# A change to a kernel

A Trainium2 kernel in Tile for eight cores. Each change is traced through the code before it is run; then its result is given, and at the end why.

## The inputs

From the reference program:

~~~python
D_MODEL = 1024
BATCH = 1
SEQ = 128
DEPTH = 2
DEC_BATCH = 1
DEC_SEQ = 1024
PAST_LEN = 128
GRID_W = 64
EXPAND = 2
D_INNER = EXPAND * D_MODEL
N_MIXERS = 2
N_FGROUPS = 8
FG_DIM = D_INNER // N_FGROUPS
N_LRU_HEADS = 8
LRU_HEAD_DIM = D_INNER // N_LRU_HEADS
LRU_C = 8.0
CONV_W = 4
CONV_LEFT = 2
EPS = 1e-6
POS_BASE = 10000.0
kernel_name = "hybrid_fnet_rglru_diffusion_step"
_drawn_inputs = setup_float32
def setup_float32(seed: int = 0) -> dict:
    key = jax.random.key(0)
    ks = iter(jax.random.split(key, 40))
    nrm = lambda shape, s: jax.random.normal(next(ks), shape, jnp.float32) * s
    D, DI = D_MODEL, D_INNER
    def lam_init():
        u = jax.random.uniform(next(ks), (2, DI), jnp.float32, 0.9, 0.999)
        p = u ** (1.0 / LRU_C)
        return jnp.log(p) - jnp.log1p(-p)
    return {
        "x_prompt": nrm((BATCH, SEQ, D), 1.0),
        "x_sample": nrm((DEC_BATCH, DEC_SEQ, D), 1.0),
        "state_lru_1": nrm((DEC_BATCH, 2, DI), 0.5),
        "c": nrm((DEC_BATCH, D), 1.0),
        "c_ctx": nrm((D,), 1.0),
        "norm_g_0": 1.0 + nrm((D,), 0.02),
        "w_ada_0": nrm((D, 3 * D), 0.5 * D ** -0.5),
        "b_ada_0": nrm((3 * D,), 0.02),
        "w_in_0": nrm((D, 2 * DI), D ** -0.5),
        "w_fmix_0": nrm((N_FGROUPS, FG_DIM, FG_DIM), FG_DIM ** -0.5),
        "b_fmix_0": nrm((DI,), 0.02),
        "w_out_0": nrm((DI, D), DI ** -0.5),
        "norm_g_1": 1.0 + nrm((D,), 0.02),
        "w_ada_1": nrm((D, 3 * D), 0.5 * D ** -0.5),
        "b_ada_1": nrm((3 * D,), 0.02),
        "w_in_1": nrm((D, 2 * DI), D ** -0.5),
        "conv_w_1": nrm((CONV_W, DI), CONV_W ** -0.5),
        "conv_b_1": nrm((DI,), 0.02),
        "w_rgate_1": nrm((2, N_LRU_HEADS, LRU_HEAD_DIM, LRU_HEAD_DIM), LRU_HEAD_DIM ** -0.5),
        "b_rgate_1": nrm((2, DI), 0.02),
        "w_igate_1": nrm((2, N_LRU_HEADS, LRU_HEAD_DIM, LRU_HEAD_DIM), LRU_HEAD_DIM ** -0.5),
        "b_igate_1": nrm((2, DI), 0.02),
        "lam_1": lam_init(),
        "w_out_1": nrm((DI, D), DI ** -0.5),
        "final_g": 1.0 + nrm((D,), 0.02),
    }
def setup_float32(seed=0):
    import zlib
    import numpy as np
    out = dict(_drawn_inputs(seed))
    spreads = {}
    factors = {'state_lru_1': 3.401,
     'norm_g_0': 8.0,
     'b_ada_0': 4.91,
     'b_fmix_0': 8.0,
     'norm_g_1': 3.249,
     'b_rgate_1': 8.0,
     'b_igate_1': 7.177,
     'final_g': 2.837}
    for name, (base, spread) in spreads.items():
        noise = np.random.default_rng([zlib.crc32(name.encode()), seed]).standard_normal(out[name].shape)
        drawn = base * np.exp(spread * noise) if base else spread * noise
        out[name] = __import__('jax').numpy.asarray(drawn.astype(out[name].dtype))
    for name, factor in factors.items():
        out[name] = (out[name] * factor).astype(out[name].dtype)
    return out
def setup_inputs():
    return {k: jnp.asarray(v).astype(jnp.bfloat16) for k, v in setup_float32(0).items()}
~~~

## The kernel

This version passes the check below.

~~~python
import numpy as np
import ml_dtypes
from contextlib import ExitStack
import concourse.bass as bass
import concourse.tile as tile
from concourse import mybir
from concourse.kernels.custom_comms.operand import get_peer_info
from concourse.libnrt import ArmIdentity
BF = mybir.dt.bfloat16
F32 = mybir.dt.float32
ACT = mybir.ActivationFunctionType
ALU = mybir.AluOpType
RG = [list(range(8))]
C8 = ("core_a", "core_b", "hbm")
EPS = 1e-6
def input_shard_spec():
    return {
        "x_prompt": (None, C8, None),
        "x_sample": (None, C8, None),
        "state_lru_1": (None, None, C8),
        "w_ada_0": (None, C8),
        "b_ada_0": (C8,),
        "w_ada_1": (None, C8),
        "b_ada_1": (C8,),
        "w_fmix_0": (C8, None, None),
        "b_fmix_0": (C8,),
        "conv_w_1": (None, C8),
        "conv_b_1": (C8,),
        "w_rgate_1": (None, C8, None, None),
        "b_rgate_1": (None, C8),
        "w_igate_1": (None, C8, None, None),
        "b_igate_1": (None, C8),
        "lam_1": (None, C8),
    }
def _tables():
    bf = ml_dtypes.bfloat16
    n, d = 1024, 1024
    q = d // 4
    omega = 1.0 / (10000.0 ** (np.arange(q, dtype=np.float32) / np.float32(q)))
    t = np.arange(n)
    er = (t // 64)[:, None].astype(np.float32) * omega
    ec = (t % 64)[:, None].astype(np.float32) * omega
    pos = np.concatenate([np.sin(er), np.cos(er), np.sin(ec), np.cos(ec)], -1).astype(bf)
    s = np.arange(256)[:, None].astype(np.int64)
    kc = np.concatenate([np.arange(0, 512, 2), np.arange(1, 512, 2), [512]])[None, :]
    ks = np.concatenate([np.arange(0, 512, 2), np.arange(1, 512, 2)])[None, :]
    cs = np.concatenate([np.cos(2 * np.pi * (s * kc % 1024) / 1024), np.sin(2 * np.pi * (s * ks % 1024) / 1024)], 1) / 32.0
    c = np.arange(256)[:, None] * np.arange(256)[None, :] % 256
    chan = np.concatenate([np.cos(2 * np.pi * c / 256), np.sin(2 * np.pi * c / 256)], 1) / 16.0
    p = np.arange(128)[:, None] * np.arange(128)[None, :] % 128
    pr = np.concatenate([np.cos(2 * np.pi * p / 128), -np.sin(2 * np.pi * p / 128)], 1) / np.sqrt(128.0)
    alt = np.ones((1, 256))
    alt[0, 1::2] = -1
    alt /= 32.0
    return dict(
        pos=pos, cs=cs.astype(bf), chan=chan.astype(bf), pr=pr.astype(bf), alt=alt.astype(bf),
        idb=np.eye(128).astype(bf), idf=np.eye(128).astype(np.float32),
        ones=np.ones((128, 128)).astype(bf),
    )
def _arms():
    arms = [ArmIdentity(k, n=512) for k in range(512)]
    return {(a.node_id_4, a.logical): a for a in arms}
def kernel(tc, ins, outs):
    nc = tc.nc
    T = {k: nc.inline_tensor(v, name="tab_" + k) for k, v in _tables().items()}
    dep = mybir.DependencyInfo(mybir.DependencyClass.Sync, mybir.DependencyReason.DATA)
    ET = mybir.EngineType
    with ExitStack() as top:
        sb = top.enter_context(tc.sbuf_pool(name="sb", bufs=1))
        wb = top.enter_context(tc.sbuf_pool(name="wb", bufs=2))
        PP = {}
        pstack = top.enter_context(ExitStack())
        def psum_phase(n, **bufs):
            pstack.close()
            PP.clear()
            for k, b in bufs.items():
                PP[k] = pstack.enter_context(tc.psum_pool(name=f"{k}{n}", bufs=b, reuse_waits="tile"))
        psum_phase(0, bk=8)
        l0 = ExitStack()
        cur = [l0.enter_context(tc.sbuf_pool(name="l0", bufs=1)), l0.enter_context(tc.sbuf_pool(name="w0", bufs=2))]
        def big():
            return PP["big"].tile([128, 1536], F32, name="big")
        def bank(dt=F32):
            return PP["bk"].tile([128, 512 if dt == F32 else 1024], dt, name="bk")
        def banks(n=3):
            return [bank() for _ in range(n)]
        def S(shape, dt, name):
            return sb.tile(shape, dt, name=name)
        def L(shape, dt, name):
            return cur[0].tile(shape, dt, name=name)
        def W(shape, dt, name, **kw):
            return cur[1].tile(shape, dt, name=name, **kw)
        def off(c):
            return 512 * (c // 3) + 144 * (c % 3)
        BANKS = ((0, 3), (3, 3), (6, 2))
        mall = [S([128, 24, 2], F32, f"mall{i}") for i in range(2)]
        HC = ((0, 1), (1, 2), (2, 4), (4, 6), (6, 8))
        hall = [L([128, 8, c1 - c0, 144], BF, f"hall{c0}") for c0, c1 in HC]
        y0a = [L([128, 8, 144], BF, f"y0a{t}") for t in range(2)]
        es = top.enter_context(ExitStack())
        cc = es.enter_context(tc.collective(replica_groups=RG, shared_outs=[x[:] for x in (*mall, *hall, *y0a)], sems=9))
        sems = list(cc.sems)
        top.enter_context(tc.manual_schedule(engines={ET.PE, ET.Activation, ET.DVE, ET.SP, ET.Pool}))
        def xchg(dst, src, gather):
            sem = sems.pop(0)
            if gather:
                kw = dict(repeat="R p f -> S p R f")
            else:
                kw = dict(rearrange="R p S f -> S p R f")
            inc = cc.remote_dma_broadcast_einops(dst, src, remote_sem=sem, **kw)
            cc.wait_inc(sem, inc, acquire=[dst])
            return cc.last_trigger
        def after(d, t):
            tc.add_manual_dep(d.ins, t.ins.name, dep, reason="order")
            return d
        V_ = nc.vector
        A_ = nc.scalar
        mm = nc.tensor.matmul
        ld = nc.sync.dma_start
        def r128(ap):
            return ap.rearrange("(a p) -> a p", p=128)
        def kp(ap):
            return ap.rearrange("(k p) n -> p k n", p=128)
        prA = S([16, 128], BF, "prA")
        prA2 = S([11, 128], BF, "prA2")
        prB = S([13, 128], BF, "prB")
        prC = S([26, 128], BF, "prC")
        idb = S([128, 128], BF, "idb")
        xs = L([128, 1024], BF, "xs")
        xp = L([16, 1024], BF, "xp")
        pos = L([128, 1024], BF, "pos")
        wada = [L([128, 8, 384], BF, f"wada{i}") for i in range(2)]
        for r0, ap in ((0, r128(ins["c"][0, :])), (8, r128(ins["c_ctx"][:]))):
            A_.dma_start(prA[r0:r0 + ap.shape[0], :], ap)
        A_.dma_start(idb[:], T["idb"][:, :])
        A_.dma_start(xp[:], ins["x_prompt"][0, :, :])
        nc.gpsimd.dma_start(prA2[0:3, :], r128(ins["b_ada_0"][:]))
        nc.gpsimd.dma_start(prA2[3:11, :], r128(ins["norm_g_0"][:]))
        ld(xs[:], ins["x_sample"][0, :, :])
        pid = nc.sync.partition_id()
        ld(pos[:], T["pos"][bass.ds(pid * 128, 128), :])
        ld(wada[0][:], kp(ins["w_ada_0"][:, :]))
        w0 = kp(ins["w_in_0"][:, :])
        wu0 = L([128, 8, 256], BF, "wu0")
        wz0 = L([128, 8, 256], BF, "wz0")
        ld(wu0[:], w0[:, :, bass.ds(pid * 256, 256)])
        wfm = L([128, 2, 256], BF, "wfm")
        ld(wfm[:], kp(ins["w_fmix_0"][0, :, :]))
        chan = L([128, 2, 512], BF, "chan")
        ld(chan[:], kp(T["chan"][:, :]))
        def memset(shape, dt, name, v):
            t = S(shape, dt, name)
            nc.gpsimd.memset(t[:], v)
            return t
        epst = memset([128, 1], F32, "epst", EPS)
        ss = S([128, 3], F32, "ss")
        ones = memset([128, 128], BF, "ones", 1.0)
        def preload(name):
            A_.preload_act_table_set(name)
        preload("natural_log_exp_and_others")
        idf = S([128, 128], F32, "idf")
        onesf = memset([128, 128], F32, "onesf", 1.0)
        V_.tensor_copy(idf[:], idb[:])
        def transp_rows(src, n, name):
            ps = bank(BF)
            nc.tensor.transpose(ps[:, 0:n], src[0:n, :], idb[0:n, 0:n])
            o = S([128, n], F32, name)
            V_.tensor_copy(o[:], ps[:, 0:n])
            return o
        junk = L([128, 1024], BF, "junk")
        xpos = L([128, 1024], F32, "xpos")
        pA = transp_rows(prA, 16, "pA")
        cm = S([128, 16], F32, "cm")
        V_.tensor_scalar(cm[:], pA[:], -80.0, None, ALU.max)
        A_.activation(cm[:], cm[:], ACT.Exp, scale=-1.0)
        A_.activation(junk[0:16, :], xp[:], ACT.Square, accum_out=ss[0:16, 2:3])
        hv = (slice(0, 512), slice(512, 1024))
        V_.tensor_tensor(xpos[:, hv[0]], xs[:, hv[0]], pos[:, hv[0]], ALU.add)
        V_.tensor_scalar(cm[:], cm[:], 1.0, None, ALU.add)
        V_.reciprocal(cm[:], cm[:])
        scT = S([128, 16], BF, "scT")
        V_.tensor_tensor(scT[:], cm[:], pA[:], ALU.mult)
        V_.tensor_tensor(xpos[:, hv[1]], xs[:, hv[1]], pos[:, hv[1]], ALU.add)
        for h in range(2):
            A_.activation(junk[:, hv[h]], xpos[:, hv[h]], ACT.Square, accum_out=ss[:, h:h + 1])
        V_.tensor_scalar(ss[:, 0:1], ss[:, 0:1], 1.0 / 1024, EPS, ALU.mult, ALU.add)
        A_.activation(ss[:, 0:1], ss[:, 1:2], ACT.Ln, bias=ss[:, 0:1], scale=1.0 / 1024)
        A_.activation(ss[:, 0:1], ss[:, 0:1], ACT.Exp, scale=-0.5)
        A_.activation(ss[0:16, 2:3], ss[0:16, 2:3], ACT.Ln, bias=epst[0:16, :], scale=1.0 / 1024)
        A_.activation(ss[0:16, 2:3], ss[0:16, 2:3], ACT.Exp, scale=-0.5)
        scv = scT[:].rearrange("p (j k) -> p k j", j=2)
        def ada(i, bias):
            ps = bank()
            for t in range(3):
                for k in range(8):
                    mm(ps[:, 2 * t:2 * t + 2], lhsT=wada[i][:, k, 128 * t:128 * t + 128], rhs=scv[:, k, :],
                       start=k == 0, stop=k == 7)
            mo = S([128, 3, 2], F32, f"mo{i}")
            V_.tensor_tensor(mo[:], ps[:, 0:6].rearrange("p (t j) -> p t j", j=2),
                             bias.unsqueeze(2).broadcast_to([128, 3, 2]), ALU.add)
            xchg(mall[i][:].rearrange("p (r t) j -> p r (t j)", r=8), mo[:].rearrange("p t j -> p (t j)"), True)
        def gscale(i, g):
            gs = S([128, 8, 2], F32, f"gs{i}")
            V_.scalar_tensor_tensor(gs[:], mall[i][:, 8:16, :], 1.0, g.unsqueeze(2).broadcast_to([128, 8, 2]), ALU.add, ALU.mult)
            return gs
        xn = L([128, 1024], BF, "xn")
        xpn = L([16, 1024], BF, "xpn")
        pA2 = transp_rows(prA2, 11, "pA2")
        xT = [S([128, 8, 144], F32, f"xT{i}") for i in range(2)]
        pxT = [bank() for _ in range(2)]
        def res_t(c0, c1):
            for c in range(c0, c1):
                nc.tensor.transpose(pxT[c // 4][:, 128 * (c % 4):128 * (c % 4) + 128], xpos[:, 128 * c:128 * c + 128], idf[:])
        res_t(0, 6)
        ada(0, pA2[:, 0:3])
        res_t(6, 8)
        V_.tensor_scalar(xn[:, hv[0]], xpos[:, hv[0]], ss[:, 0:1], None, ALU.mult)
        V_.tensor_scalar(xpn[:], xp[:], ss[0:16, 2:3], None, ALU.mult)
        V_.tensor_scalar(xn[:, hv[1]], xpos[:, hv[1]], ss[:, 0:1], None, ALU.mult)
        h0 = L([128, 8, 144], BF, "h0")
        ptc = [(bank(BF), 0) for _ in range(2)]
        for _ in range(3):
            b_ = bank(BF)
            ptc += [(b_, 0), (b_, 144)]
        gs0 = gscale(0, pA2[:, 3:11])
        sh0 = mall[0][:, 0:8, :]
        htr = []
        for i, (c0, c1) in enumerate(HC):
            for c in range(c0, c1):
                (ps, o), f0 = ptc[c], 128 * c
                nc.tensor.transpose(ps[:, o + 16:o + 144], xn[:, f0:f0 + 128], idb[:])
                nc.tensor.transpose(ps[:, o:o + 16], xpn[:, f0:f0 + 128], idb[0:16, 0:16])
            for c in range(c0, c1):
                ps, o = ptc[c]
                for j, sl in ((0, slice(16, 144)), (1, slice(0, 16))):
                    src = ps[:, o:o + 144][:, sl]
                    if i in (1, 3):
                        A_.activation(h0[:, c, sl], src, ACT.Identity, bias=sh0[:, c, j:j + 1], scale=gs0[:, c, j:j + 1])
                    else:
                        V_.tensor_scalar(h0[:, c, sl], src, gs0[:, c, j:j + 1], sh0[:, c, j:j + 1], ALU.mult, ALU.add)
            htr.append(xchg(hall[i][:].rearrange("p r k f -> p r (k f)"), h0[:, c0:c1, :].rearrange("p k f -> p (k f)"), True))
        preload("silu_and_others")
        AB = L([128, 2, 512], BF, "AB")
        for it in range(2):
            V_.tensor_copy(xT[0][:, 4 * it:4 * it + 4, 16:144], pxT[it][:].rearrange("p (c s) -> p c s", c=4))
            ps = bank()
            for ab in range(2):
                for k in range(2):
                    mm(ps[:, 256 * ab:256 * ab + 256],
                       lhsT=chan[:, k, 256 * ab + 128 * it:256 * ab + 128 * it + 128], rhs=wfm[:, k, :], start=k == 0, stop=k == 1)
            V_.tensor_copy(AB[:, it, :], ps[:])
        ps = bank(BF)
        for c in range(8):
            nc.tensor.transpose(ps[:, 16 * c:16 * c + 16], xp[:, 128 * c:128 * c + 128], idb[0:16, 0:16])
        V_.tensor_copy(xT[0][:, :, 0:16], ps[:, 0:128].rearrange("p (c s) -> p c s", c=8))
        def dtp(nm):
            return ins[nm][:, :].rearrange("d (t p) -> (d t) p", p=128)
        small = [(prB, 0, r128(ins["b_ada_1"][:])), (prB, 3, r128(ins["b_fmix_0"][:])), (prB, 5, r128(ins["norm_g_1"][:])),
                 (prC, 0, r128(ins["conv_b_1"][:])), (prC, 2, dtp("conv_w_1")),
                 (prC, 10, dtp("b_rgate_1")), (prC, 14, dtp("b_igate_1")), (prC, 18, dtp("lam_1")),
                 (prC, 22, ins["state_lru_1"][0, :, :].rearrange("d (t p) -> (d t) p", p=128))]
        def ld_small(n):
            for _ in range(n):
                dst, r0, ap = small.pop(0)
                ld(dst[r0:r0 + ap.shape[0], :], ap)
        after(ld(wz0[:], w0[:, :, bass.ds(pid * 256 + 2048, 256)]), htr[3])
        cst = L([128, 2, 1025], BF, "cst")
        ld(cst[:], kp(T["cs"][:, :]))
        prt = L([128, 256], BF, "prt")
        ld(prt[:], T["pr"][:, :])
        alt = L([1, 256], BF, "alt")
        ld(alt[:], T["alt"][:, :])
        ld_small(3)
        ld(wada[1][:], kp(ins["w_ada_1"][:, :]))
        ld_small(1)
        wo0 = wb.tile([128, 16, 1024], BF, name="w32")
        wo_src = ins["w_out_0"][:, :].rearrange("(ct p) n -> p ct n", p=128)
        for g in range(4):
            ld(wo0[:, 4 * g:4 * g + 4, :], wo_src[:, 4 * g:4 * g + 4, :])
            if g < 3:
                ld_small(2 if g < 2 else 1)
        w1 = kp(ins["w_in_1"][:, :])
        wu1 = wb.tile([128, 8, 2048], BF, name="w32")
        def mm_h(ps, w, t, k, start, stop):
            q = next(i for i, (c0, c1) in enumerate(HC) if c0 <= k < c1)
            kk = k - HC[q][0]
            for hf in range(2):
                mm(ps[hf][:], lhsT=w[:, k, 128 * t:128 * t + 128], rhs=hall[q][:, 4 * hf:4 * hf + 4, kk, 16:144], start=start, stop=stop)
            mm(ps[2][:, 0:128], lhsT=w[:, k, 128 * t:128 * t + 128], rhs=hall[q][:, :, kk, 0:16], start=start, stop=stop)
        up = [banks(), banks()]
        for c0, c1 in HC:
            for t in range(2):
                for k in range(c0, c1):
                    mm_h(up[t], wu0, t, k, k == 0, k == 7)
        uT = [L([128, 1153], BF, f"uT{t}") for t in range(2)]
        Ue = [L([128, 513], BF, f"Ue{t}") for t in range(2)]
        UF = [L([128, 4, 256], BF, f"UF{t}") for t in range(2)]
        Uo = [L([128, 513], BF, f"Uo{t}") for t in range(2)]
        for t in range(2):
            nc.gpsimd.memset(uT[t][:, 1024:1025], 0.0)
            A_.copy(uT[t][:, 512:1024], up[t][1][:])
            V_.tensor_copy(uT[t][:, 0:512], up[t][0][:])
            A_.copy(uT[t][:, 1025:1153], up[t][2][:, 0:128])
            rev = uT[t][:, 513:1025][:, ::-1]
            V_.tensor_tensor(Ue[t][:, 0:512], uT[t][:, 0:512], rev, ALU.add)
            V_.tensor_tensor(Uo[t][:], uT[t][:, 0:513], uT[t][:, 512:1025][:, ::-1], ALU.subtract)
            nc.gpsimd.tensor_copy(Ue[t][:, 512:513], uT[t][:, 512:513])
            for i, (U, op) in enumerate(((Ue, ALU.add), (Ue, ALU.subtract), (Uo, ALU.subtract), (Uo, ALU.add))):
                V_.tensor_tensor(UF[t][:, i, :], U[t][:, 0:256], U[t][:, 257:513][:, ::-1], op)
        g0 = []
        def zgate(t):
            zp = banks()
            for k in range(8):
                mm_h(zp, wz0, t, k, k == 0, k == 7)
            g = W([128, 1152], BF, name="g0")
            A_.activation(g[:, 1024:1152], zp[2][:, 0:128], ACT.Silu)
            for hf in range(2):
                A_.activation(g[:, 512 * hf:512 * hf + 512], zp[hf][:], ACT.Silu)
            g0.append(g)
        zgate(0)
        V = L([128, 4, 512], BF, "V")
        for m in range(4):
            ps = bank()
            eo, mm_ = divmod(m, 2)
            for par in range(2):
                for t in range(2):
                    mm(ps[:, 256 * par:256 * par + 256], lhsT=UF[t][:, 2 * eo + par, 128 * mm_:128 * mm_ + 128],
                       rhs=AB[:, t, 256 * eo:256 * eo + 256], start=t == 0, stop=t == 1)
            if m == 3:
                A_.copy(V[:, m, :], ps[:])
            else:
                V_.tensor_copy(V[:, m, :], ps[:])
        v5 = L([1, 512], BF, "v5")
        ps = bank()
        for eo, U in ((0, Ue), (1, Uo)):
            for t in range(2):
                mm(ps[0:1, 256 * eo:256 * eo + 256], lhsT=U[t][:, 256:257], rhs=AB[:, t, 256 * eo:256 * eo + 256],
                   start=t == 0, stop=t == 1)
        V_.tensor_copy(v5[:], ps[0:1, :])
        Vp = L([128, 512], BF, "Vp")
        ps = bank()
        for t in range(2):
            mm(ps[:], lhsT=uT[t][:, 1025:1153], rhs=AB[:, t, :], start=t == 0, stop=t == 1)
        A_.copy(Vp[:], ps[:])
        pB = transp_rows(prB, 13, "pB")
        ada(1, pB[:, 0:3])
        y0s = [L([128, 8, 144], BF, f"y0s{t}") for t in range(2)]
        trigs = []
        for t in range(2):
            if t:
                zgate(1)
            g = g0[t]
            bf_ = pB[:, 3 + t:4 + t]
            pp, fq, fp = banks()
            mm(pp[:, 0:128], lhsT=Vp[:, 128 * t:128 * t + 128], rhs=prt[:, 0:128], start=True, stop=False)
            mm(pp[:, 0:128], lhsT=Vp[:, 256 + 128 * t:384 + 128 * t], rhs=prt[:, 128:256], start=False, stop=True)
            ve = v5[0:1, 128 * t:128 * t + 128]
            vo = v5[0:1, 256 + 128 * t:384 + 128 * t]
            def vs(m, par):
                return V[:, m, 256 * par + 128 * t:256 * par + 128 * t + 128]
            for m in range(2):
                mm(pp[:, 128:129], lhsT=vs(m, 0), rhs=cst[:, m, 512:513], start=m == 0, stop=False)
            mm(pp[:, 128:129], lhsT=ve, rhs=alt[0:1, 0:1], start=False, stop=True)
            for par in range(2):
                o = fq[:, 256 * par:256 * par + 256]
                for m in range(2):
                    mm(o, lhsT=vs(2 + m, par), rhs=cst[:, m, 513 + 256 * par:769 + 256 * par], start=m == 0, stop=m == 1 and par == 0)
                if par:
                    mm(o, lhsT=vo, rhs=alt[0:1, :], start=False, stop=True)
            for par in range(2):
                o = fp[:, 256 * par:256 * par + 256]
                for m in range(2):
                    mm(o, lhsT=vs(m, par), rhs=cst[:, m, 256 * par:256 * par + 256], start=m == 0, stop=m == 1 and par == 1)
                if not par:
                    mm(o, lhsT=ve, rhs=alt[0:1, :], start=False, stop=True)
            def nat(ap):
                return ap.rearrange("p (j two) -> p two j", two=2)
            def par_(ap):
                return ap.rearrange("p (two j) -> p two j", two=2)
            Pb = W([128, 512], BF, name="Pb")
            Qs = W([128, 512], BF, name="Qs")
            Y = W([128, 1024], BF, name="Y0")
            V_.scalar_tensor_tensor(y0s[t][:, :, 0:16], pp[:, 0:128].rearrange("p (r s) -> p r s", r=8), bf_,
                                    g[:, 1024:1152].rearrange("p (r s) -> p r s", r=8), ALU.add, ALU.mult)
            V_.tensor_scalar(Y[:, 512:513], pp[:, 128:129], bf_, None, ALU.add)
            V_.tensor_copy(nat(Qs[:]), par_(fq[:]))
            A_.activation(nat(Pb[:]), par_(fp[:]), ACT.Identity, bias=bf_)
            V_.tensor_tensor(Y[:, 0:512], Pb[:, 0:512], Qs[:], ALU.subtract)
            V_.tensor_tensor(Y[:, 513:1024][:, ::-1], Pb[:, 1:512], Qs[:, 1:512], ALU.add)
            V_.tensor_tensor(y0s[t][:, :, 16:144], Y[:].rearrange("p (r s) -> p r s", r=8),
                             g[:, 0:1024].rearrange("p (r s) -> p r s", r=8), ALU.mult)
            trigs.append(xchg(y0a[t][:], y0s[t][:], False))
        for g in range(4):
            d = ld(wu1[:, 2 * g:2 * g + 2, :], w1[:, 2 * g:2 * g + 2, 0:2048])
            if g:
                after(d, trigs[g // 2])
        wr = [[None, None], [None, None]]
        for gi, nm in enumerate(("w_rgate_1", "w_igate_1")):
            for d in range(2):
                w = S([128, 2, 256], BF, f"wg{gi}{d}")
                ld(w[:], kp(ins[nm][d, 0, :, :]))
                wr[gi][d] = w
        pC = transp_rows(prC, 26, "pC")
        def lam_consts():
            lam = pC[:, 18:22]
            e1 = S([128, 4], F32, "e1")
            A_.activation(e1[:], lam, ACT.Abs)
            A_.activation(e1[:], e1[:], ACT.Exp, scale=-1.0)
            A_.activation(e1[:], e1[:], ACT.Ln, bias=1.0)
            sp = S([128, 4], F32, "sp")
            V_.tensor_scalar(sp[:], lam, -1.0, 0.0, ALU.mult, ALU.max)
            V_.tensor_tensor(sp[:], sp[:], e1[:], ALU.add)
            sp4n = S([128, 4], F32, "sp4n")
            sp2 = S([128, 4], F32, "sp2")
            V_.tensor_scalar(sp4n[:], sp[:], -4.0, None, ALU.mult)
            V_.tensor_scalar(sp2[:], sp[:], 2.0, None, ALU.mult)
            bh = S([128, 8], F32, "bh")
            V_.tensor_scalar(bh[:], pC[:, 10:18], 0.5, None, ALU.mult)
            diag = S([128, 8, 128], BF, "diag")
            for i in range(8):
                V_.tensor_scalar(diag[:, i, :], idb[:], pC[:, 2 + i:3 + i], None, ALU.mult)
            return sp4n, sp2, bh, diag
        def out_mm(wo, ya, ps, t, b):
            c0, n = BANKS[b]
            for c in range(c0, c0 + n):
                for r in range(8):
                    mm(ps[b][:, 144 * (c - c0):144 * (c - c0) + 144], lhsT=wo[:, 2 * r + t, 128 * c:128 * c + 128], rhs=ya[:, r, :],
                       start=t == 0 and r == 0 and c == c0, stop=t == 1 and r == 7 and c == c0 + n - 1)
        def out_evac(ps, gate, xin, xout, b):
            c0, n = BANKS[b]
            for c in range(c0, c0 + n):
                o = ps[b][:, 144 * (c - c0):144 * (c - c0) + 144]
                V_.scalar_tensor_tensor(xout[:, c, 16:144], o[:, 16:144], gate[:, c, 0:1], xin[:, c, 16:144], ALU.mult, ALU.add)
                V_.scalar_tensor_tensor(xout[:, c, 0:16], o[:, 0:16], gate[:, c, 1:2], xin[:, c, 0:16], ALU.mult, ALU.add)
        po = banks()
        for b in range(3):
            out_mm(wo0, y0a[0], po, 0, b)
        preload("natural_log_exp_and_others")
        sp4n, sp2, bh, diag = lam_consts()
        gs1 = gscale(1, pB[:, 5:13])
        for b in range(3):
            out_mm(wo0, y0a[1], po, 1, b)
        sh1 = mall[1][:, 0:8, :]
        gate1 = mall[1][:, 16:24, :]
        xg = S([128, 8, 146], BF, "xg")
        sq = L([128, 8, 144], BF, "sq")
        h1 = S([128, 8, 144], BF, "h1")
        R = S([128, 146], F32, "R")
        nc.gpsimd.memset(R[:, 144:146], 1.0)
        V_.tensor_copy(xg[:, :, 144:146], sh1)
        for b, (c0, n) in enumerate(BANKS):
            out_evac(po, mall[0][:, 16:24, :], xT[0], xT[1], b)
            A_.activation(sq[:, c0:c0 + n, :], xT[1][:, c0:c0 + n, :], ACT.Square)
            for j, sl, w in ((0, slice(16, 144), 128), (1, slice(0, 16), 16)):
                V_.tensor_tensor(xg[:, c0:c0 + n, sl], xT[1][:, c0:c0 + n, sl],
                                 gs1[:, c0:c0 + n, j:j + 1].broadcast_to([128, n, w]), ALU.mult)
        es.close()
        l0.close()
        cur[0] = top.enter_context(tc.sbuf_pool(name="l1", bufs=1, reuse_waits="tile"))
        cur[1] = top.enter_context(tc.sbuf_pool(name="w1", bufs=2, reuse_waits="tile"))
        u1a = [L([128, 8, 146], BF, f"u1a{t}") for t in range(2)]
        y1a = [L([128, 8, 144], BF, f"y1a{t}") for t in range(2)]
        sta = S([128, 8, 4], F32, "sta")
        fins = [L([128, 8, 512], BF, f"fins{h}") for h in range(2)]
        finp = L([16, 8, 1024], BF, "finp")
        cc = top.enter_context(tc.collective(replica_groups=RG, shared_outs=[x[:] for x in (*u1a, *y1a, *fins, finp, sta)], sems=8))
        sems = list(cc.sems)
        cats = [L([128, 1158], BF, f"cat{t}") for t in range(2)]
        for t in range(2):
            for c0, c1 in ((0, 2), (1026, 1029), (1157, 1158)):
                nc.gpsimd.memset(cats[t][:, c0:c1], 0.0)
        ubs = [L([128, 2], F32, f"ub{t}") for t in range(2)]
        def cat_part(eng, t, r0, r1, j):
            c0, w, src = (2, 128, u1a[t][:, r0:r1, 16:144]) if j == 0 else (1029, 16, u1a[t][:, r0:r1, 0:16])
            dst = cats[t][:, c0 + w * r0:c0 + w * r1].rearrange("p (r s) -> p r s", r=r1 - r0)
            if eng is A_:
                A_.activation(dst, src, ACT.Identity, bias=ubs[t][:, j:j + 1])
            else:
                V_.tensor_scalar(dst, src, ubs[t][:, j:j + 1], None, ALU.add)
        u1s = [L([128, 8, 146], BF, f"u1s{t}") for t in range(2)]
        g1 = [L([128, 8, 144], BF, f"g1{t}") for t in range(2)]
        trigs = []
        for t in range(2):
            ps = banks()
            def u_mm(r, k):
                b = r // 3
                c0, n = BANKS[b]
                mm(ps[b][:, 146 * (r - c0):146 * (r - c0) + 146], lhsT=wu1[:, k, 256 * r + 128 * t:256 * r + 128 * t + 128],
                   rhs=xg[:, k, :], start=k == 0 and r == c0, stop=k == 7 and r == c0 + n - 1)
            if t == 0:
                pss = bank()
                for k in range(8):
                    for r in range(8):
                        u_mm(r, k)
                    for c in {5: range(6), 7: range(6, 8)}.get(k, ()):
                        mm(pss[:, 0:144], lhsT=ones[:], rhs=sq[:, c, :], start=c == 0, stop=c == 7)
                A_.activation(R[:, 0:144], pss[:, 0:144], ACT.Ln, bias=epst[:], scale=1.0 / 1024)
                A_.activation(R[:, 0:144], R[:, 0:144], ACT.Exp, scale=-0.5)
                preload("exp_and_others")
            else:
                for r in range(8):
                    for k in range(8):
                        u_mm(r, k)
            for b, (c0, n) in enumerate(BANKS):
                if t and b == 2:
                    A_.copy(ubs[0][:], u1a[0][:, 0, 144:146])
                    cat_part(A_, 0, 0, 3, 0)
                    cat_part(V_, 0, 3, 8, 0)
                    cat_part(A_, 0, 0, 8, 1)
                V_.tensor_tensor(u1s[t][:, c0:c0 + n, :], ps[b][:, 0:146 * n].rearrange("p (r s) -> p r s", r=n),
                                 R[:].unsqueeze(1).broadcast_to([128, n, 146]), ALU.mult)
            trigs.append(xchg(u1a[t][:], u1s[t][:], False))
        wz1 = wb.tile([128, 8, 2048], BF, name="w32")
        for g in range(4):
            after(ld(wz1[:, :, 512 * g:512 * g + 512], w1[:, :, 2048 + 512 * g:2560 + 512 * g]), trigs[1])
        gB = S([128, 1024], BF, "gB")
        after(ld(gB[:], ins["final_g"][:].partition_broadcast(128)), trigs[1])
        wo1 = wb.tile([128, 16, 1024], BF, name="w32")
        wo1_src = ins["w_out_1"][:, :].rearrange("(ct p) n -> p ct n", p=128)
        for g in range(4):
            after(ld(wo1[:, 4 * g:4 * g + 4, :], wo1_src[:, 4 * g:4 * g + 4, :]), trigs[1])
        uc = [L([128, 1152], BF, f"uc{t}") for t in range(2)]
        def gate_mm(gi, d, jt):
            ps = big()
            for k in range(2):
                for o0, n in ((0, 512), (512, 512), (1024, 128)):
                    mm(ps[:, o0:o0 + n], lhsT=wr[gi][d][:, k, 128 * jt:128 * jt + 128], rhs=uc[k][:, o0:o0 + n],
                       start=k == 0, stop=k == 1)
            return ps
        V_.tensor_copy(ubs[1][:], u1a[1][:, 0, 144:146])
        for r0, r1, j in ((0, 5, 0), (5, 8, 0), (0, 8, 1)):
            cat_part(V_, 1, r0, r1, j)
        psum_phase(1, bk=5, big=1)
        for t in range(2):
            ps = banks()
            b_ = pC[:, t:t + 1]
            for j, (o0, n, i0) in enumerate(((0, 512, 0), (512, 512, 512), (1024, 128, 1027))):
                for k in range(4):
                    mm(ps[j][:, 0:n], lhsT=diag[:, 2 * k + t, :], rhs=cats[t][:, i0 + k:i0 + k + n], start=k == 0, stop=k == 3)
                if j == 1:
                    V_.tensor_scalar(uc[t][:, o0:o0 + n], ps[j][:, 0:n], b_, None, ALU.add)
                else:
                    A_.activation(uc[t][:, o0:o0 + n], ps[j][:, 0:n], ACT.Identity, bias=b_)
        first = gate_mm(0, 0, 0)
        psum_phase(2, bk=2, big=2)
        xn1 = W([128, 1152], F32, name="a", bufs=4)[:].rearrange("p (c s) -> p c s", c=8)
        nc.gpsimd.tensor_tensor(xn1, xg[:, :, 0:144], R[:, 0:144].unsqueeze(1).broadcast_to([128, 8, 144]), ALU.mult)
        for j, sl, w in ((0, slice(16, 144), 128), (1, slice(0, 16), 16)):
            nc.gpsimd.tensor_tensor(h1[:, :, sl], xn1[:, :, sl], sh1[:, :, j:j + 1].broadcast_to([128, 8, w]), ALU.add)
        def z_mm(t, b, ps, dep_on=None):
            c0, n = BANKS[b]
            for r in range(c0, c0 + n):
                for k in range(8):
                    m = mm(ps[:, 144 * (r - c0):144 * (r - c0) + 144], lhsT=wz1[:, k, (2 * r + t) * 128:(2 * r + t) * 128 + 128],
                           rhs=h1[:, k, :], start=k == 0 and r == c0, stop=k == 7 and r == c0 + n - 1)
                    if dep_on is not None:
                        after(m, dep_on)
                        dep_on = None
        def g1v(t, b):
            c0, n = BANKS[b]
            return g1[t][:, c0:c0 + n, :].rearrange("p r s -> p (r s)")
        st = S([128, 4], F32, "st")
        y1s = [L([128, 8, 144], BF, f"y1s{t}") for t in range(2)]
        un = {}
        yd = {}
        def gates(jt, d):
            x = 2 * d + jt
            rp = gate_mm(0, d, jt) if (jt, d) != (0, 0) else first
            a = W([128, 1152], F32, name="a", bufs=4)
            A_.activation(a[:], rp[:, 0:1152], ACT.Tanh, bias=bh[:, x:x + 1], scale=0.5)
            ip = gate_mm(1, d, jt)
            ti = W([128, 1152], BF, name="ti")
            A_.activation(ti[:], ip[:, 0:1152], ACT.Tanh, bias=bh[:, 4 + x:5 + x], scale=0.5)
            q = W([128, 1152], BF, name="q", bufs=3)
            last = A_.activation(q[:], a[:], ACT.Tanh, bias=sp2[:, x:x + 1], scale=sp2[:, x:x + 1])
            A_.activation(a[:], a[:], ACT.Exp, bias=sp4n[:, x:x + 1], scale=sp4n[:, x:x + 1])
            iu = W([128, 1152], BF, name="iu", bufs=3)
            un[jt, d] = (a, q, iu, ti)
            return last
        def gated_in(jt, d):
            a, q, iu, ti = un[jt, d]
            V_.tensor_scalar(ti[:], ti[:], 1.0, None, ALU.add)
            V_.tensor_tensor(iu[:], ti[:], uc[jt][:], ALU.mult)
            V_.scalar_tensor_tensor(iu[:], a[:], 1.0, iu[:], ALU.add, ALU.mult)
        def root(jt, d):
            q = un[jt, d][1]
            A_.activation(q[:], q[:], ACT.Sqrt, scale=0.25)
        def times(eng, jt, d):
            _, q, iu, _ = un[jt, d]
            eng.tensor_tensor(iu[:], iu[:], q[:], ALU.mult)
        def scan(jt, d):
            x = 2 * d + jt
            a, q, iu, _ = un[jt, d]
            y = W([128, 1152], BF, name=f"y{d}", bufs=2 - d)
            init = pC[:, 22 + x:23 + x]
            def rv(z, s0, e0):
                return z[:, s0:e0][:, ::-1] if d else z[:, s0:e0]
            V_.tensor_tensor_scan(rv(y, 0, 1024), rv(a, 0, 1024), rv(iu, 0, 1024), init, ALU.mult, ALU.add)
            V_.tensor_tensor_scan(rv(y, 1024, 1152), rv(a, 1024, 1152), rv(iu, 1024, 1152), 0.0, ALU.mult, ALU.add)
            e = 1024 if d else 1151
            (A_.copy if jt else nc.gpsimd.tensor_copy)(st[:, x:x + 1], y[:, e:e + 1])
            yd[jt, d] = y
        def y_out(jt):
            for s0, s1, o0, o1 in ((0, 1024, 16, 144), (1024, 1152, 0, 16)):
                (V_ if jt else nc.gpsimd).tensor_tensor(y1s[jt][:, :, o0:o1], yd[jt, 0][:, s0:s1].rearrange("p (r s) -> p r s", r=8),
                                 yd[jt, 1][:, s0:s1].rearrange("p (r s) -> p r s", r=8), ALU.add)
            xchg(y1a[jt][:], y1s[jt][:], False)
        yz = []
        def gated(t):
            o = L([128, 8, 144], BF, f"yz{t}")
            if t:
                V_.tensor_tensor(o[:], y1a[t][:], g1[t][:], ALU.mult)
            else:
                for r0 in (0, 4):
                    nc.gpsimd.tensor_tensor(o[:, r0:r0 + 4, :], y1a[t][:, r0:r0 + 4, :], g1[t][:, r0:r0 + 4, :], ALU.mult)
            yz.append(o)
        xrow = xT[0][:].rearrange("p c s -> p (c s)")[:, 0:1024]
        gateB = S([128, 1024], F32, "gateB")
        dg = W([128, 1152], F32, name="a", bufs=4)[:, 0:1024].rearrange("p (c s) -> p c s", c=8)
        nc.gpsimd.tensor_tensor(dg, idf[:].unsqueeze(1).broadcast_to([128, 8, 128]),
                                gate1[:, :, 0:1].broadcast_to([128, 8, 128]), ALU.mult)
        def rows(dst, f):
            for h in range(2):
                ps = bank()
                for c in range(4):
                    f(ps[:, 128 * c:128 * c + 128], 4 * h + c)
                V_.tensor_copy(dst[:, 512 * h:512 * h + 512], ps[:])
        gates(0, 0)
        rows(xrow, lambda o, c: nc.tensor.transpose(o, xT[1][:, c, 16:144], idf[:]))
        gated_in(0, 0)
        gates(0, 1)
        rows(gateB, lambda o, c: mm(o, lhsT=onesf[:], rhs=dg[:, c, :], start=True, stop=True))
        gated_in(0, 1)
        gates(1, 0)
        for b in range(3):
            ps = bank()
            z_mm(0, b, ps)
            V_.tensor_copy(g1v(0, b), ps[:, 0:144 * BANKS[b][1]])
        gated_in(1, 0)
        for jt, d in ((0, 0), (0, 1), (1, 0)):
            root(jt, d)
        times(V_, 0, 0)
        times(nc.gpsimd, 0, 1)
        times(nc.gpsimd, 1, 0)
        scan(0, 0)
        scan(0, 1)
        y_out(0)
        late = gates(1, 1)
        root(1, 1)
        for r0 in (0, 4):
            A_.activation(g1[0][:, r0:r0 + 4, :], g1[0][:, r0:r0 + 4, :], ACT.Silu)
        for b in range(3):
            ps = bank() if b < 2 else big()
            z_mm(1, b, ps, late if b == 0 else None)
            A_.activation(g1v(1, b), ps[:, 0:144 * BANKS[b][1]], ACT.Silu)
        preload("natural_log_exp_and_others")
        scan(1, 0)
        gated_in(1, 1)
        times(V_, 1, 1)
        gated(0)
        scan(1, 1)
        y_out(1)
        xchg(sta[:], st[:], True)
        psum_phase(3, bk=8)
        pr_ = [bank() for _ in range(5)]
        pc_ = bank()
        RC = ((0, 256), (256, 512), (512, 768), (768, 896), (896, 1024))
        def out_row(t, q, r0=0, r1=8):
            n0, n1 = RC[q]
            for r in range(r0, r1):
                mm(pr_[q][:, 0:n1 - n0], lhsT=yz[t][:, r, 16:144], rhs=wo1[:, 2 * r + t, n0:n1],
                   start=t == 0 and r == 0, stop=t == 1 and r == 7)
        def out_col(t):
            for c in range(8):
                for r in range(8):
                    mm(pc_[:, 16 * c:16 * c + 16], lhsT=wo1[:, 2 * r + t, 128 * c:128 * c + 128], rhs=yz[t][:, r, 0:16],
                       start=t == 0 and r == 0 and c == 0, stop=t == 1 and r == 7 and c == 7)
        for r0 in (0, 4):
            for q in range(5):
                out_row(0, q, r0, r0 + 4)
        gated(1)
        xf = W([128, 1152], F32, name="a", bufs=4)[:, 0:1024]
        xq = W([128, 1152], BF, name="q", bufs=3)[:, 0:1024]
        xw = W([128, 1152], BF, name="iu", bufs=3)[:, 0:1024]
        sq = W([128, 1152], BF, name="ti")[:, 0:1024]
        acc = S([128, 5], F32, "acc")
        rr = S([128, 2], F32, "rr")
        fs = W([128, 1152], BF, name="y0")[:, 0:1024]
        fp_ = W([128, 1152], BF, name="y1", bufs=1)[0:16, 0:1024]
        for q in range(5):
            sl = slice(*RC[q])
            out_row(1, q)
            V_.tensor_tensor(xf[:, sl], pr_[q][:, 0:RC[q][1] - RC[q][0]], gateB[:, sl], ALU.mult)
            V_.tensor_tensor(xq[:, sl], xf[:, sl], xrow[:, sl], ALU.add)
            A_.activation(sq[:, sl], xq[:, sl], ACT.Square, accum_out=acc[:, q:q + 1])
            nc.gpsimd.tensor_tensor(xw[:, sl], xq[:, sl], gB[:, sl], ALU.mult)
        V_.tensor_reduce(rr[:, 1:2], acc[:, 0:4], mybir.AxisListType.X, ALU.add)
        V_.tensor_scalar(rr[:, 1:2], rr[:, 1:2], 1.0 / 1024, EPS, ALU.mult, ALU.add)
        A_.activation(rr[:, 0:1], acc[:, 4:5], ACT.Ln, bias=rr[:, 1:2], scale=1.0 / 1024)
        A_.activation(rr[:, 0:1], rr[:, 0:1], ACT.Exp, scale=-0.5)
        for hh in range(2):
            V_.tensor_scalar(fs[:, 512 * hh:512 * hh + 512], xw[:, 512 * hh:512 * hh + 512], rr[:, 0:1], None, ALU.mult)
        def prompt_out():
            out_col(0)
            out_col(1)
            xp1 = S([128, 2, 8, 16], F32, "xp1")
            xpb = S([128, 2, 8, 16], BF, "xpb")
            V_.tensor_tensor(xp1[:, 0], pc_[:, 0:128].rearrange("p (c s) -> p c s", c=8),
                             gate1[:, :, 1:2].broadcast_to([128, 8, 16]), ALU.mult)
            V_.tensor_tensor(xpb[:, 0], xp1[:, 0], xT[1][:, :, 0:16], ALU.add)
            A_.activation(xpb[:, 1], xpb[:, 0], ACT.Square)
            pn = bank(BF)
            for c in range(8):
                nc.tensor.transpose(pn[0:16, 128 * c:128 * c + 128], xpb[:, 0, c, :], idb[:])
            ps = bank()
            for c in range(8):
                mm(ps[0:16, 0:1], lhsT=xpb[:, 1, c, :], rhs=ones[:, 0:1], start=c == 0, stop=c == 7)
            rp_ = S([16, 1], F32, "rp_")
            A_.activation(rp_[:], ps[0:16, 0:1], ACT.Ln, bias=epst[0:16, :], scale=1.0 / 1024)
            A_.activation(rp_[:], rp_[:], ACT.Exp, scale=-0.5)
            V_.scalar_tensor_tensor(fp_, pn[0:16, :], rp_[:], gB[0:16, :], ALU.mult, ALU.mult)
        by = _arms()
        s0, s1, s2 = sems.pop(0), sems.pop(0), sems.pop(0)
        parts = [(s0, fins[0], fs[:, 0:512]), (s1, fins[1], fs[:, 512:1024]), (s2, finp, fp_)]
        def to_root(group):
            for arm in tc.SwitchCoreId([ET.Pool]):
                base = arm.logical - arm.logical % 8
                rank = arm.logical - base
                root_pa = by[arm.node_id_4, base].pa
                p = get_peer_info(arm.pa, root_pa)
                n = sum(bin(get_peer_info(by[arm.node_id_4, base + r].pa, root_pa).peer_dma_mask).count("1") for r in range(8))
                for sem, dst, src in group:
                    cc.remote_dma(dst[:, rank, :], src, remote_sem=sem, pid=p.peer_pid, routing_id=p.peer_routing_id,
                                  dma_engine_mask=p.peer_dma_mask)
                if rank == 0:
                    for sem, dst, src in group:
                        cc.wait_inc(sem, n, acquire=[dst[:]])
        to_root(parts[0:2])
        with tc.If(pid == 0):
            ys = outs[1][0, :, :].rearrange("(r p) f -> p r f", p=128)
            for hh in range(2):
                ld(ys[:, :, 512 * hh:512 * hh + 512], fins[hh][:])
        prompt_out()
        to_root(parts[2:3])
        stp = S([128, 2, 8, 2], F32, "stp")
        V_.tensor_copy(stp[:], sta[:].rearrange("p r (d t) -> p d r t", d=2))
        ps, = banks(1)
        nc.tensor.transpose(ps[0:32, 0:128], stp[:].rearrange("p d r t -> p (d r t)"), idf[:])
        sto = S([32, 128], BF, "sto")
        V_.tensor_copy(sto[:], ps[0:32, 0:128])
        with tc.If(pid == 0):
            ld(outs[0][0, :, :].rearrange("(r p) f -> p r f", p=16), finp[:])
            ld(outs[2][0, :, :].rearrange("d (a p) -> (d a) p", p=128), sto[:])
~~~

## The check

Each version is built for the chip and then run in the instruction-level simulator with its race detector on. The run must end, and the outputs must be finite and agree with the reference within bounds. A version can fail by a data race, a semaphore race, a deadlock, NaN or inf, wrong values, a read of memory that it has not written, or a refusal by the build. The simulator fills memory that was never written with NaN and refuses most reads of bytes that still belong to an earlier tile. Tile gives a tile its slot at its first write; tiles of one tag take their slots in the order in which the code first writes them, while other ready work may be reordered; a deadlock over slots is found when the kernel is built.

## Change 1, to the kernel above

~~~diff
--- before.py
+++ after.py
@@ -520,8 +520,7 @@
         for g in range(4):
             after(ld(wo1[:, 4 * g:4 * g + 4, :], wo1_src[:, 4 * g:4 * g + 4, :]), trigs[1])
         uc = [L([128, 1152], BF, f"uc{t}") for t in range(2)]
-        def gate_mm(gi, d, jt):
-            ps = big()
+        def gate_mm(gi, d, jt, ps):
             for k in range(2):
                 for o0, n in ((0, 512), (512, 512), (1024, 128)):
                     mm(ps[:, o0:o0 + n], lhsT=wr[gi][d][:, k, 128 * jt:128 * jt + 128], rhs=uc[k][:, o0:o0 + n],
@@ -541,8 +540,9 @@
                     V_.tensor_scalar(uc[t][:, o0:o0 + n], ps[j][:, 0:n], b_, None, ALU.add)
                 else:
                     A_.activation(uc[t][:, o0:o0 + n], ps[j][:, 0:n], ACT.Identity, bias=b_)
-        first = gate_mm(0, 0, 0)
+        first = gate_mm(0, 0, 0, big())
         psum_phase(2, bk=2, big=2)
+        bigA, bigB = big(), big()
         xn1 = W([128, 1152], F32, name="a", bufs=4)[:].rearrange("p (c s) -> p c s", c=8)
         nc.gpsimd.tensor_tensor(xn1, xg[:, :, 0:144], R[:, 0:144].unsqueeze(1).broadcast_to([128, 8, 144]), ALU.mult)
         for j, sl, w in ((0, slice(16, 144), 128), (1, slice(0, 16), 16)):
@@ -563,24 +563,31 @@
         y1s = [L([128, 8, 144], BF, f"y1s{t}") for t in range(2)]
         un = {}
         yd = {}
-        def gates(jt, d):
+        def gates(jt, d, pr, pi, order):
             x = 2 * d + jt
-            rp = gate_mm(0, d, jt) if (jt, d) != (0, 0) else first
+            rp = gate_mm(0, d, jt, pr) if (jt, d) != (0, 0) else first
+            ip = gate_mm(1, d, jt, pi)
             a = W([128, 1152], F32, name="a", bufs=4)
-            A_.activation(a[:], rp[:, 0:1152], ACT.Tanh, bias=bh[:, x:x + 1], scale=0.5)
-            ip = gate_mm(1, d, jt)
             ti = W([128, 1152], BF, name="ti")
-            A_.activation(ti[:], ip[:, 0:1152], ACT.Tanh, bias=bh[:, 4 + x:5 + x], scale=0.5)
             q = W([128, 1152], BF, name="q", bufs=3)
-            last = A_.activation(q[:], a[:], ACT.Tanh, bias=sp2[:, x:x + 1], scale=sp2[:, x:x + 1])
-            A_.activation(a[:], a[:], ACT.Exp, bias=sp4n[:, x:x + 1], scale=sp4n[:, x:x + 1])
             iu = W([128, 1152], BF, name="iu", bufs=3)
+            A_.activation(rp[:, 0:1152], rp[:, 0:1152], ACT.Tanh, bias=bh[:, x:x + 1], scale=0.5)
+            for i in order:
+                if i == "i":
+                    A_.activation(ti[:], ip[:, 0:1152], ACT.Tanh, bias=bh[:, 4 + x:5 + x], scale=0.5)
+                else:
+                    last = A_.activation(q[:], rp[:, 0:1152], ACT.Tanh, bias=sp2[:, x:x + 1], scale=sp2[:, x:x + 1])
+            A_.activation(a[:], rp[:, 0:1152], ACT.Exp, bias=sp4n[:, x:x + 1], scale=sp4n[:, x:x + 1])
             un[jt, d] = (a, q, iu, ti)
             return last
-        def gated_in(jt, d):
+        def gated_in(jt, d, pool=False):
             a, q, iu, ti = un[jt, d]
-            V_.tensor_scalar(ti[:], ti[:], 1.0, None, ALU.add)
-            V_.tensor_tensor(iu[:], ti[:], uc[jt][:], ALU.mult)
+            if pool:
+                nc.gpsimd.tensor_tensor(iu[:], ti[:], uc[jt][:], ALU.mult)
+                V_.tensor_tensor(iu[:], iu[:], uc[jt][:], ALU.add)
+            else:
+                V_.tensor_scalar(ti[:], ti[:], 1.0, None, ALU.add)
+                V_.tensor_tensor(iu[:], ti[:], uc[jt][:], ALU.mult)
             V_.scalar_tensor_tensor(iu[:], a[:], 1.0, iu[:], ALU.add, ALU.mult)
         def root(jt, d):
             q = un[jt, d][1]
@@ -625,18 +632,19 @@
                 for c in range(4):
                     f(ps[:, 128 * c:128 * c + 128], 4 * h + c)
                 V_.tensor_copy(dst[:, 512 * h:512 * h + 512], ps[:])
-        gates(0, 0)
+        gates(0, 0, None, bigA, "iq")
         rows(xrow, lambda o, c: nc.tensor.transpose(o, xT[1][:, c, 16:144], idf[:]))
         gated_in(0, 0)
-        gates(0, 1)
+        gates(0, 1, bigA, bigB, "qi")
         rows(gateB, lambda o, c: mm(o, lhsT=onesf[:], rhs=dg[:, c, :], start=True, stop=True))
         gated_in(0, 1)
-        gates(1, 0)
+        gates(1, 0, bigB, bigA, "qi")
         for b in range(3):
             ps = bank()
             z_mm(0, b, ps)
+            if b == 2:
+                gated_in(1, 0)
             V_.tensor_copy(g1v(0, b), ps[:, 0:144 * BANKS[b][1]])
-        gated_in(1, 0)
         for jt, d in ((0, 0), (0, 1), (1, 0)):
             root(jt, d)
         times(V_, 0, 0)
@@ -644,18 +652,18 @@
         times(nc.gpsimd, 1, 0)
         scan(0, 0)
         scan(0, 1)
-        y_out(0)
-        late = gates(1, 1)
+        late = gates(1, 1, bigA, bigB, "iq")
         root(1, 1)
         for r0 in (0, 4):
             A_.activation(g1[0][:, r0:r0 + 4, :], g1[0][:, r0:r0 + 4, :], ACT.Silu)
         for b in range(3):
-            ps = bank() if b < 2 else big()
+            ps = bank() if b < 2 else bigA
             z_mm(1, b, ps, late if b == 0 else None)
             A_.activation(g1v(1, b), ps[:, 0:144 * BANKS[b][1]], ACT.Silu)
         preload("natural_log_exp_and_others")
         scan(1, 0)
-        gated_in(1, 1)
+        gated_in(1, 1, True)
+        y_out(0)
         times(V_, 1, 1)
         gated(0)
         scan(1, 1)
~~~

### Trace

1. The hunks, in order.
 - `gate_mm` takes its PSUM tile `ps` as an argument instead of calling `big()`.
 - `first` gets `big()` from phase 1 explicitly. After `psum_phase(2, bk=2, big=2)`, two handles `bigA, bigB` are made once.
 - `gates` gains `pr, pi, order`. It issues both gate products first and writes the first Tanh in place into `rp` (PSUM). `a` is now first written by the Exp.
 - `gated_in` gains a Pool form with `ti*uc + uc`.
 - The call sites pass bigA/bigB, and `gated_in(1, 0)` moves before the third `g1v(0, b)` copy.
 - `y_out(0)` moves after `gated_in(1, 1, True)`, and the third `z_mm(1, ...)` uses `bigA`.

2. PSUM space. A `big` tile is 1536 fp32 = 6 KiB, or three banks. Phase 1 is 5 + 3 = 8 banks and phase 2 is 2 + 6 = 8. Only two `big()` calls remain in phase 2, for two slots, so no third tile waits for a slot. `rows` and `z_mm` b = 0, 1 use `bank()`, which has two slots whose holders are evacuated by DVE or ACT.

3. Does `first` survive the phase change? It is written in phase 1 and used in `gates(0, 0)` after its pool closed. The old text also read it there, so that read alone settles little about the new accesses: a Tanh write into it, and reads by the second Tanh and the Exp. A tile's release depends on all of its accessors, so the hold on `first` now lasts until `A_.activation(a[:], rp[:, 0:1152], ACT.Exp, ...)` of (0,0). Any phase 2 tile over those banks must wait for that Exp.

4. Does that longer hold close a cycle? In `gates(0, 0, None, bigA, "iq")`, ACT runs Tanh on `first`, Tanh of `ip` (bigA), Tanh to `q`, then Exp. If bigA lay over `first`, PE would wait for the Exp while the Exp stood behind the `ip` Tanh, which is a deadlock. Pools opened in the order bk, big put phase 1 `bk` on banks 0-4 and `big` on 5-7. Phase 2 puts `bk` on 0-1 and the big slots on 2-4 and 5-7. bigA is written first and, taking slots in ascending order, gets 2-4, over finished convolution banks. bigB gets 5-7 and waits for Exp(0,0). The allocator's choice of slot is not printed, so this remains the main doubt.

5. The rotation, by hand, with queues in program order.
 - (0,0): rp = first, ip = bigA. No wait on ACT's later work under the layout of step 4.
 - (0,1): rp = bigA, whose earlier reader is the `ti` Tanh of (0,0), already ahead on ACT. ip = bigB waits for Exp(0,0), also ahead. "qi" only delays the `ip` Tanh.
 - (1,0): rp = bigB waits for the `ti` Tanh of (0,1). ip = bigA waits for Exp(0,1).
 - (1,1): rp = bigA waits for the `ti` Tanh of (1,0). ip = bigB waits for Exp(1,0).
 Each PE wait points to an earlier `gates` call, and each ACT wait to PE work of the same call, so the rotation makes no loop.

6. `z_mm(1, 2, bigA, ...)`. `late` is the `q` Tanh of (1,1), and its edge falls on b = 0. At b = 2, PE's write into bigA must follow Exp(1,1), its last reader; Tile tracks that write-after-read. The output is 288 columns in bigA's first bank. `start=k == 0 and r == c0` clears that bank's bits, per the Trainium skill's PSUM page, so r = 7's first product finds clear bits and overwrites. ACT's earlier in-place write changes no bits. The sums are right.

7. Is the in-place Tanh legal? The output is fp32 in PSUM, where ScalarE may write 4-byte dtypes, and 1152 elements are under the 4K free limit given for PSUM. The same instruction touches its own elements only. Tile orders the next ACT read behind the write. While ACT works on `rp`, PE may be writing `ip`, always in the other three banks, so no bank is shared. The values match the old path: the Tanh result stays fp32, as `a` did.

8. When `gate_mm` reuses bigA after a Tanh wrote it, each of the three chunks (512, 512, 128) has its own bank and `start=k == 0`, so stale Tanh data is overwritten. No NaN can be met here: every read is of columns 0 to 1151, which the three chunks cover.

9. SBUF tags. `a` has 4 slots in the order xn1, dg, a00, a01, a10, a11, xf. a10 needs xn1, whose readers are the two `h1` Pool operations. a11 needs dg, read by the `gateB` matmuls on PE before `gates(1, 0)`. Both are done without Exp(1,0) or Exp(1,1). `ti` has 2 slots: ti10 needs `gated_in(0, 0)`, ti11 needs `gated_in(0, 1)`, both earlier on DVE. `q` has 3: q11 needs `times(V_, 0, 0)`, which needs `root(0, 0)`, ahead on ACT. `iu` has 3: iu11, now first written by Pool, needs scan(0,0), which precedes it.

10. Moving `gated_in(1, 0)`. DVE now waits for a10 and ti10 before evacuating z b = 2. Could ACT need that copy to produce them? ACT's inputs are bigA and bigB, whose PE products come before `z_mm(0, ...)`. The bank stays held a while, and the next taker, `z_mm(1, 1)`, only waits.

11. Moving `y_out(0)`. `y1` has one slot: y(0,1) must be read before scan(1,1) writes. The code has `y_out(0)`, then `times(V_, 1, 1)`, `gated(0)`, `scan(1, 1)`, so the release comes ahead. `y0` has two slots, and scan(1,0) takes the second before `y_out(0)` frees the first. On Pool the multiply waits for ti11 from ACT, then the adds follow. ti11 depends on PE, bigB and Exp(1,0), none of which need Pool's later work or y1a[0]. Semaphore pops keep their order, u1a twice, y1a[0], y1a[1], sta, then three: 8 of 8.

12. The Pool multiply. Operands are bf16 in SBUF (`ti`, `uc[1]`, `iu`), with no PSUM, which suits GpSimd. DVE then adds `uc`, giving (ti+1)·uc with a bf16 rounding of the product instead of one of ti+1. Near ti = -1 the error is a bf16 fraction of uc, about what the stored bf16 `ti` already carries. It feeds one of the four scans. The DVE read after the Pool write has a tracked semaphore.

13. Weighing. No certain fault was found. The riskiest access is PE's bigA write in `gates(0, 0)` while `first` is held to its Exp. What closes it is `psum_phase(1, bk=5, big=1)` followed by `psum_phase(2, bk=2, big=2)`, with bigA written before bigB. If the slots went the other way, a deadlock at build would be met first. The forecast is a pass.

Verdict before the run: it passes the check (chance of passing: 77 in 100).

### Result

The version deadlocked.

~~~text
concourse.bass_interp.DeadlockException: Deadlock detected!
Core 0, ins I-1074, BassTilePoolBoundary (release boundary of pool big1) from kernel.py::74 deadlocked waiting for instruction I-1107, InstActivation from kernel.py::580 to complete in instruction I-1074
Core 0, ins I-1074, BassTilePoolBoundary (release boundary of pool big1) from kernel.py::74 deadlocked waiting for instruction I-1106, InstActivation from kernel.py::579 to complete in instruction I-1074
Core 0, ins I-1074, BassTilePoolBoundary (release boundary of pool big1) from kernel.py::74 deadlocked waiting for instruction I-3576, BassTileRelease from test.py::544 to start in instruction I-1074
Core 0, ins I-1079, BassTilePoolBoundary (alloc boundary of pool big2) from kernel.py::77 deadlocked waiting for instruction I-1074, BassTilePoolBoundary (release boundary of pool big1) from kernel.py::74 to start in instruction I-1079
Core 0, ins I-1094, InstMatmult from kernel.py::526 deadlocked waiting for instruction I-1079, BassTilePoolBoundary (alloc boundary of pool big2) from kernel.py::77 to complete in instruction I-1094
Core 0, ins I-1095, InstMatmult from kernel.py::526 deadlocked waiting for instruction I-1079, BassTilePoolBoundary (alloc boundary of pool big2) from kernel.py::77 to complete in instruction I-1095
Core 0, ins I-1095, InstMatmult from kernel.py::526 deadlocked waiting for instruction I-1094, InstMatmult from kernel.py::526 to start in instruction I-1095
Core 0, ins I-1096, InstMatmult from kernels/kernel.
~~~

## Trying a fix

The release boundary of `big1` (I-1074) waits for I-1106 at line 579, the `q` Tanh, and I-1107 at line 580, the Exp, the last readers of `first`. The alloc boundary of `big2` (I-1079) waits for I-1074, and matmuls I-1094 and I-1095 at line 526 wait for I-1079. So the hold is on the whole pool, not on one slot: step 4's spared `bigA` does not exist. The message is cut; the closing link is likely the `ti` Tanh, which needs `bigA` and stands ahead of both readers through "iq". Keeping the first Tanh in `rp` set this off. Every access to `first` must precede the first ACT wait on `big2`. "qi" alone leaves the Exp behind, so the Exp joins the `q` branch. The other calls use only `big2` tiles.

~~~diff
--- before.py
+++ after.py
@@ -578,5 +578,5 @@
                 else:
                     last = A_.activation(q[:], rp[:, 0:1152], ACT.Tanh, bias=sp2[:, x:x + 1], scale=sp2[:, x:x + 1])
-            A_.activation(a[:], rp[:, 0:1152], ACT.Exp, bias=sp4n[:, x:x + 1], scale=sp4n[:, x:x + 1])
+                    A_.activation(a[:], rp[:, 0:1152], ACT.Exp, bias=sp4n[:, x:x + 1], scale=sp4n[:, x:x + 1])
             un[jt, d] = (a, q, iu, ti)
             return last
@@ -633,5 +633,5 @@
                     f(ps[:, 128 * c:128 * c + 128], 4 * h + c)
                 V_.tensor_copy(dst[:, 512 * h:512 * h + 512], ps[:])
-        gates(0, 0, None, bigA, "iq")
+        gates(0, 0, None, bigA, "qi")
         rows(xrow, lambda o, c: nc.tensor.transpose(o, xT[1][:, c, 16:144], idf[:]))
         gated_in(0, 0)
~~~

ACT now runs Tanh, `q` Tanh and Exp on `first` without any `big2` product, so `big1` can be released and the `bigA` matmuls start. In later "qi" calls the Exp only moves ahead of the `ti` Tanh. Its `a` slot needs `xn1` for (1,0) and `dg` for (1,1), whose readers do not wait for it. Slot counts and values stay. A fault in the moved `y_out(0)` or the Pool product could still be hidden, which is the smaller weight: a pass is expected. Chance of passing: 87 in 100.

The patched version passed the check.

The run confirms that, with both readers of `first` ahead of the `ti` Tanh, the ordering completes and the check passes; it was not run on a chip. The patch cures the fault. It gives up "iq" in `gates(0, 0)` and moves the Exp ahead of the `ti` Tanh in (0,1) and (1,0) too, which no run tested alone. Writing the (0,0) Tanh into `a`, as before, is another place to mend.

## Why change 1 failed

The rule comes from the message: `big2` opens only after every accessor of the tile in `big1` has finished. `tc.manual_schedule` keeps ScalarE's instructions in the written order, so no reader of `first` may stand there behind an instruction that needs a `big2` tile. The `ti` Tanh needs the product in `bigA`, and under "iq" it stood ahead of the `q` Tanh and the Exp. In the earlier passing kernel the one reader of `first` was the first Tanh, ahead of anything needing phase 2.

On a chip. The build stops while the instructions are being ordered, so no program exists and nothing reaches a chip.

The trace in hindsight. Step 4 met the right cycle and dismissed it: "bigA is written first and, taking slots in ascending order, gets 2-4, over finished convolution banks." It assumed that the new pool waits bank by bank. Step 3 had the needed fact, that the hold on `first` lasts to the Exp.

Even on step 4's own layout, big2 spans banks 2 to 7 and overlaps `first` on 5 to 7. `pstack.close()` stands between `first` and its readers, and "iq" puts the `ti` Tanh ahead of the last two. That showed the cycle for any wait at pool level. `reuse_waits="tile"` could suggest finer waits, but the trace neither cited nor tested it.

Step 5's "No wait on ACT's later work" for (0,0) falls with step 4. So does its close, "Each PE wait points to an earlier `gates` call": the PE write of bigA in (0,0) waits, through the boundary, for the `q` Tanh and the Exp of that same call. Step 13 called the danger a matter of slot order; it was not. The semaphore count in step 11 and the tag rotation in step 9 recount correctly, and the patched version keeps both.

To carry over. When a change adds later readers to a PSUM tile whose pool is closed in between, check that none of them is queued behind an instruction that needs a new pool whose banks overlap the old one's, counting that new pool as blocked whole until the old pool's last accessor is done.
